# A change to a kernel

A Trainium2 kernel in raw Bass. Each change is traced through the code before it is run; then its result is given, and at the end why.

## The inputs

From the reference program:

~~~python
D_MODEL = 1024
BATCH = 1
SEQ = 256
DEPTH = 1
M_HEADS = 4
M_HEAD_DIM = 128
M_WIDTH = M_HEADS * M_HEAD_DIM
M_CHUNK = 128
CONV_WIDTH = 4
N_HEADS = 8
N_KV_GROUPS = 2
N_REP = N_HEADS // N_KV_GROUPS
N_HEAD_DIM = 64
N_WIDTH = N_HEADS * N_HEAD_DIM
N_KV_WIDTH = N_KV_GROUPS * N_HEAD_DIM
CMP_BLOCK = 32
CMP_STRIDE = 16
CMP_HIDDEN = 2 * N_HEAD_DIM
SEL_BLOCK = 64
SEL_TOPK = 16
WINDOW = 512
NSA_Q_BLOCK = 64
REL_BUCKETS = 32
REL_MAX_DIST = 1024
N_BRANCH = 2
BRANCH_WIDTH = 512
D_FF = -(-8 * D_MODEL // (3 * 256)) * 256
RMS_EPS = 1e-6
BIG = 1e9
IN_SIZES = (M_WIDTH, M_WIDTH, M_WIDTH, M_WIDTH, M_HEADS, M_HEADS,
            N_WIDTH, 6 * N_KV_WIDTH, 3 * N_HEADS, N_BRANCH * D_MODEL)
D_IN_TOTAL = sum(IN_SIZES)
MEM_LEN = 256
EPS = 1e-6
GLA_HEADS = 4
GLA_DK = D_MODEL // 8
GLA_DV = D_MODEL // 4
GLA_GATE_RANK = 16
GLA_GATE_TEMP = 16.0
GLA_CHUNK = 64
DSA_HEADS = 8
DSA_KV_HEADS = 2
DSA_HEAD_DIM = 128
IDX_HEADS = 8
IDX_DIM = 64
IDX_TOPK_MAX = 256
Q_BLOCK = 128
def setup_inputs(seed=0):
    out = dict(first_inputs(seed))
    for name, value in second_inputs(seed + 1).items():
        if name != "x":
            out[name + "_2"] = value
    return out
def setup_inputs(seed=0):
    import zlib
    import numpy as np
    out = dict(_drawn_inputs(seed))
    spreads = {}
    factors = {'g_mlstm_head': 5.229,
     'g_mem_2': 8.0,
     'b_gla_a2_2': 3.368,
     'gla_norm_2': 45.553,
     'dsa_q_norm_2': 38.992,
     'dsa_k_norm_2': 35.07,
     'idx_k_norm_2': 19.335,
     'mem_q_norm_2': 8.0,
     'mem_k_norm_2': 8.0,
     'b_r1_2': 64.0,
     'b_r2_2': 48.096,
     'g_ffn_2': 8.0}
    for name, (base, spread) in spreads.items():
        noise = np.random.default_rng([zlib.crc32(name.encode()), seed]).standard_normal(out[name].shape)
        drawn = base * np.exp(spread * noise) if base else spread * noise
        out[name] = jnp.asarray(drawn.astype(out[name].dtype))
    for name, factor in factors.items():
        out[name] = (out[name] * factor).astype(out[name].dtype)
    return out
~~~

## The kernel

This version passes the check below. Parts that the changes do not touch are left out, as marked.

~~~python
from contextlib import ExitStack
import math
import numpy as np
import concourse.bass as bass
from concourse import mybir
F32 = mybir.dt.float32
F32R = mybir.dt.float32r
ALU = mybir.AluOpType
ACT = mybir.ActivationFunctionType
AX = mybir.AxisListType
P = 128
T = 256
# ... lines 13 to 20 left out
CONV = 4
MH, MD = 4, 128
NH, NG, ND = 8, 2, 64
NREP = NH // NG
CMP_BLOCK, CMP_STRIDE = 32, 16
NCMP = (T - CMP_BLOCK) // CMP_STRIDE + 1
CMP_PAIRS = CMP_BLOCK // 2
# ... lines 28 to 70 left out
def constants():
# ... lines 72 to 75 left out
    after = (i[None, :] > i[:, None]).astype(f)
    t = np.arange(T)
    ends = np.arange(NCMP) * CMP_STRIDE + CMP_BLOCK - 1
    seen = (ends[None, :] <= t[:, None]).astype(f)
    return {
# ... lines 81 to 86 left out
        "c_seen": seen.reshape(TT, P, NCMP).transpose(1, 0, 2).copy(),
# ... lines 88 to 95 left out
    def did(self, *step):
        self.n += 1
        self.plan[step] = self.n
        return self.sem, 1
    def done(self, *step):
        return self.sem, self.plan.get(step, 1)
def program(nc, dram, out, plan):
# ... lines 103 to 114 left out
    ident = sb("ident", [P, P])
# ... lines 116 to 123 left out
    cols = sb("cols", [P, 2, P])
# ... lines 125 to 136 left out
    bank = [ctx.enter_context(nc.psum_tensor(f"bank{b}", [P, 512], F32)) for b in range(8)]
    def place(offset, name, shape, dtype=F32):
        with ExitStack() as into:
            if offset:
                sb("before_" + name, [P, offset // 4], into=into)
            return sb(name, shape, dtype, into=into)
# ... lines 143 to 155 left out
    def col(name, i=0):
        tile, at = ROW[name]
        return cols[:, tile, at + i:at + i + 1]
    KB = 1024
    strip = place(0, "strip", [P, NH, T])
    mixT_hi = place(0, "mixT_hi", [P, KT, T], F32R)
    w_cmp1 = place(8 * KB, "w_cmp1_sb", [P, 2, CMP_PAIRS, P])
    blk = place(24 * KB, "blk", [P, 2, CMP_PAIRS, NG, NCMP])
    cmp_in = place(24 * KB + 3840, "cmp_in", [P, 2, NG, T + 1])
    lg2 = place(8 * KB, "lg2", [P, NREP, T])
    k_tok = place(16 * KB, "k_tok", [P, MH, MD])
    wv = place(18 * KB, "wv", [P, MH, MD + 1])
    c1 = place(18 * KB + 2080, "c1", [P, MH, MD + 1])
    hh = place(18 * KB + 4160, "hh", [P, TT, MH, MD + 1])
    hn = place(18 * KB + 8320, "hn", [P, TT, MH, MD])
    nqT = place(32 * KB, "nqT", [P, 4, T])
    qk_pre = place(36 * KB, "qk_pre", [P, 8, 3 + T])
    ysT_lo = place(36 * KB, "ysT_lo", [P, KT, T], F32R)
    AT = 36 * KB + 8288
    qk = place(AT, "qk", [P, 8, T])
    sig = place(AT + 8 * KB, "sig", [P, 8, T])
    mixT_lo = place(AT + 8 * KB, "mixT_lo", [P, KT, T], F32R)
    AT += 16 * KB
    v1 = place(AT, "v1", [P, TT, MH, MD + 1])
    AT += 4128
    sig_o = place(AT, "sig_o", [P, TT, M_W])
    mix2 = sig_o
    oh_rev = place(AT + 4 * KB, "oh_rev", [BUCKETS + 1, REV])
    rev = place(AT + 4 * KB + 1536, "rev", [NH, REV])
    kT = place(AT + 4 * KB, "kT", [P, 2, NG, T])
    v_sw = place(AT + 8 * KB, "v_sw", [P, TT, 2, N_KV])
    mergeT = place(AT + 10 * KB, "mergeT", [P, 16, T])
    pT = place(AT + 18 * KB, "pT", [P, TT, MH, P])
    yy = place(AT + 22 * KB, "yy", [P, TT, MH, P])
# ... lines 190 to 195 stand in the diff
    sb("below_first", [P, AT // 4], into=first_ctx)
    def one(name, shape, dtype=F32):
        return sb(name, shape, dtype, into=first_ctx)
    rel = one("rel", [BUCKETS + 1, NH])
    seen = one("seen", [P, TT, NCMP])
    w_cmp2k = one("w_cmp2k", [P, 2, ND])
    w_cmp2v = one("w_cmp2v", [P, ND])
    b_small = one("b_small", [P, NSMALL])
    b_vs = one("b_vs", [P, 2, N_KV])
    b_fg = one("b_fg", [P, MH])
    b_conv = one("b_conv", [P, 8])
    gate_in = one("gate_in", [P, TT, NSMALL])
    nsa_gate = one("nsa_gate", [P, TT, 3 * NH])
    fz = one("fz", [P, TT, MH])
    fa = one("fa", [P, TT, MH])
    fe = one("fe", [P, TT, MH])
    lf = one("lf", [P, TT, MH])
    bc = one("bc", [P, 2, TT, MH])
    cc = one("cc", [P, TT, MH])
    cm = one("cm", [P, TT, MH])
    cx = one("cx", [P, MH])
    m1 = one("m1", [P, MH])
    mm = one("mm", [P, TT, MH])
    w_st = one("w_st", [P, 3, MH])
    em = one("em", [P, TT, MH])
# ... lines 221 to 227 stand in the diff
    ec = one("ec", [P, TT, NH, NCMP])
    mc = one("mc", [P, TT, NH])
    sc = one("sc", [P, TT, NH])
    pcT = sig[0:NCMP, :, :].rearrange("p a b -> p (a b)").rearrange("p (t h q) -> p t h q", t=TT, h=NH)
    lg = xn[:, :, :].rearrange("p t (h k) -> p t h k", h=NREP)
    mx = one("mx", [P, 2, NREP])
    sm = one("sm", [P, 2, NREP])
    aT = qk[:, :, :].rearrange("p (b t h) (i q) -> p b t (h i) q", b=2, t=TT, i=2)
    def lg_nsa(u):
        return lg2[:, :, :] if u % 3 == 2 else lg[:, u % 3, :, :]
    first_ctx.close()
    gated = place(0, "gated", [P, 2, T])
    hT = place(2 * KB, "hT", [P, 2, T])
    h_hi, h_lo = (place((4 + 2 * i) * KB, "h_" + n, [P, 2, T], F32R) for i, n in enumerate(("hi", "lo")))
    NSMALL2 = GRANK + IDIM + IH
    R_ = NGRP + NEXP
    small2 = place(8 * KB, "small2", [P, KT, NSMALL2])
    small2_parts = place(8 * KB + 2816, "small2_parts", [P, KT, 2, NSMALL2], F32R)
    small3 = place(8 * KB, "small3", [P, KT, R_])
    EIGHT = [8 * KB + 8448 + 4608 + 8 * KB * i for i in range(11)]
    mem = place(EIGHT[0], "mem", [P, TT, D])
# ... lines 249 to 344 left out
    loads = {n: sem("load_" + n) for n in ("x", "ident", "const", "rows", "rows2", "broadcast", "rel", "small", "cmp", "broadcast2", "rev", "copies", "strip", "twice", "mem", "second",
# ... lines 346 to 352 left out
    setup_pe, setup_vec, setup_act, setup_pool = (count("setup_" + e) for e in ("pe", "vec", "act", "pool"))
    norm_pe, norm_vec, norm_act, norm_pool = (count("norm_" + e) for e in ("pe", "vec", "act", "pool"))
    in1_pe, in1_vec, in1_act = (count("in1_" + e) for e in ("pe", "vec", "act"))
    ml_pe, ml_vec, ml_act, ml_pool = (count("mlstm_" + e) for e in ("pe", "vec", "act", "pool"))
    ns_pe, ns_vec, ns_act, ns_pool = (count("nsa_" + e) for e in ("pe", "vec", "act", "pool"))
# ... lines 358 to 367 left out
    STREAM = [("qk", "w_in", C_MQ, 4), ("nq", "w_in", C_NQ, 2), ("kv", "w_in", C_KV, 3),
              ("vo", "w_in", C_MV, 4), ("merge", "w_in", C_MERGE, 8),
# ... lines 370 to 434 left out
    def high(act, end):
        for s in range(split["hi"], end):
# ... lines 437 to 443 left out
            act.activation(HIGHS[HI_SLOT[s]], RAWS[SLOT[s]], ACT.Copy).then_inc(w_hi_ready, 1)
# ... lines 445 to 451 left out
    def split_hi(act, name, j=0):
        high(act, min(SLAB[name] + j + 1 + HI, SLABS))
    def split_lo(vec, name, j=0):
# ... lines 455 to 476 left out
    def slab_tokens(pe, s, operand, ready=None, steps=None):
# ... lines 478 to 484 left out
    def slabs(pe, name, kind, operand, start=0, end=4, ready=None):
        for j in range(start, end):
            slab_in(pe, SLAB[name] + j)
            kind(pe, SLAB[name] + j, operand, ready if j == start else None).then_inc(slab_used, 1)
    def narrow_parts_hi(act, name, src, parts, *ready):
        for w in ready:
            act.wait_ge(*w)
        act.activation(parts[:, :, 0, :], src[:, :, :], ACT.Copy).then_inc(*norm_act.did("narrow", name))
# ... lines 493 to 528 left out
    def norm_scale(vec, name, src, dst=None):
# ... lines 530 to 533 left out
        for t in range(TT):
            vec.tensor_scalar((xn if dst is None else dst)[:, t, :], src[:, t, :], ss[:, 2 + t:3 + t], None, ALU.mult)\
               .then_inc(*norm_vec.did("scale", name, t))
# ... lines 537 to 547 left out
    def turned(act, name, n, dst, gain):
        for k in range(n):
            act.wait_ge(*norm_pe.done("turn", name, k | 1 if k | 1 < n else k))
            act.activation(dst[:, k, :], bank[4 + k // 2][:, (k % 2) * T:(k % 2 + 1) * T], ACT.Copy,
                           scale=gain(k)).then_inc(*norm_act.did("gain", name, k))
# ... lines 553 to 639 left out
    def attend_act(act, name, rstd, store, meanwhile):
        units = units_of(name)
        def exponents(n):
# ... lines 643 to 645 left out
            for h in range(4):
                src = bank[4 + 2 * n + h // 2][:, (h % 2) * T:(h % 2 + 1) * T] if name == "mem" else lg[:, n % 2, h, 0:K]
                act.activation(lg[:, n % 2, h, 0:K], src, ACT.Exp, bias=smx[:, n % 2, h:h + 1],
                               scale=rstd(tt, g)[:, h:h + 1], accum_out=ssm[:, n % 2, h:h + 1])\
# ... lines 650 to 670 left out
    def norm_gain(act, name, gain, hi):
        act.wait_ge(*setup_vec.done("cols", ROW[gain][0]))
# ... lines 673 to 754 left out
    def units_vec(vec, name, between=None, last=None):
# ... lines 756 to 777 left out
    def row_load(eng, name, src, lo=0, hi=P):
        tile, at = ROW[name]
        n = src.shape[0]
        eng.dma_start(rows[at:at + n, tile, lo:hi], src).then_inc(loads["rows2" if tile else "rows"], 16)
# ... lines 782 to 785 left out
    def _(sp):
        sp.dma_start(x[:, :, :], dram["x"][0].rearrange("(t p) d -> p t d", p=P)).then_inc(loads["x"], 16)
# ... lines 788 to 813 left out
        sp.dma_start(rows[at:at + 3, tile, :], vector_rows(b_in[C_KV:C_KV + 3 * N_KV])).then_inc(loads["rows"], 16)
        sp.dma_start(rows[at + 3:at + 4, tile, :], vector_rows(b_in[C_KV + 4 * N_KV:C_KV + 5 * N_KV]))\
            .then_inc(loads["rows"], 16)
# ... lines 817 to 820 left out
        for name, matrix, c, n in STREAM:
# ... lines 822 to 844 left out
            if name == "kv":
                sp.wait_ge(loads["rev"], 16)
                sp.dma_start(dram["rev_copies"], spread(dram["rev"], (0, P), (1, REV))).then_inc(loads["copies"], 16)
                sp.wait_ge(loads["copies"], 16)
                src = bass.AP(tensor=dram["rev_copies"].tensor, offset=P - 1,
                              ap=[[REV - 1, P], [P * REV, NH], [1, T]])
                sp.dma_start(strip[:, :, :], src).then_inc(loads["strip"], 16)
# ... lines 852 to 858 left out
    def _(pool):
# ... lines 860 to 862 left out
        pool.memset(v1[:, :, :, MD:MD + 1], 1.0).then_inc(*setup_pool.did("ones_v"))
# ... lines 864 to 875 left out
        def load(dst, src, name):
            pool.dma_start(dst, src).then_inc(loads[name], 16)
# ... lines 878 to 886 left out
        for j in range(2):
            load(w_cmp1[:, j, :, :], dram["w_cmp1"][0, j].rearrange("(n p) h -> p n h", p=P), "cmp")
        load(w_cmp2k[:, 0, :], dram["w_cmp2"][0, 0], "cmp")
        load(w_cmp2k[:, 1, :], dram["w_cmp2"][0, 0], "cmp")
        load(w_cmp2v[:, :], dram["w_cmp2"][0, 1], "cmp")
        load(seen[:, :, :], dram["c_seen"], "cmp")
        pool.wait_ge(*setup_vec.done("cols", 0))
        pool.wait_ge(loads["twice"], 16 * 4)
        evicted(pool, SLAB["kv"])
        for j in range(2):
            for g in range(NG):
                blocks = spread(cmp_in[:, j, g, 1:], (2, CMP_PAIRS), (CMP_STRIDE, NCMP))
                tile, at = ROW["pe"]
                pe_cols = along(cols[:, tile, at + CMP_PAIRS * j:at + CMP_PAIRS * (j + 1)], NCMP)
                pool.tensor_tensor(blk[:, j, :, g, :], blocks, pe_cols, ALU.add).then_inc(*ns_pool.did("blk", j, g))
# ... lines 902 to 911 left out
    def _(act):
        def load(dst, src, name):
            act.dma_start(dst, src).then_inc(loads[name], 16)
        load(ident[:, :], dram["c_ident"], "ident")
# ... lines 916 to 919 left out
        norm_square(act, "mix", x, (loads["x"], 16))
# ... lines 921 to 925 left out
        narrow_parts_hi(act, "small1", small1, small1_parts, (loads["small"], 32))
# ... lines 927 to 929 left out
        def qk_out(j):
            slab_out(act, "qk", j)
            for n in range(2):
# ... lines 933 to 935 left out
                act.activation(qk[:, m, :], half(SLAB["qk"] + j, n), ACT.Identity, bias=b_conv[:, m:m + 1],
                               scale=col("conv", 8 * (CONV - 1) + m)).then_inc(*half_read(SLAB["qk"] + j))
            split_hi(act, "qk", j)
        def silu(n):
            act.wait_ge(*ml_vec.done("conv", n))
            act.activation(qk[:, n, :], qk[:, n, :], ACT.Silu).then_inc(*ml_act.did("silu", n))
        act.wait_ge(*ml_vec.done("b_conv"))
        qk_out(0)
        act.wait_ge(*setup_vec.done("rev"))
        load(dram["rev"], rev[:, :], "rev")
        act.wait_ge(*ml_vec.done("fa"))
        act.activation(fe[:, :, :], fa[:, :, :], ACT.Exp, scale=-1.0).then_inc(*ml_act.did("fe"))
        act.wait_ge(*ml_act.done("fe"))
        act.activation(fe[:, :, :], fe[:, :, :], ACT.Ln, bias=1.0).then_inc(*ml_act.did("ln"))
# ... lines 950 to 952 left out
        split_hi(act, "nq", 0)
        split_hi(act, "nq", 1)
        for c in range(TT):
            act.wait_ge(*ml_vec.done("yy", c))
            act.activation(yy[:, c, :, :], yy[:, c, :, :], ACT.Exp, scale=-1.0).then_inc(*ml_act.did("yy", c))
        act.wait_ge(*ml_vec.done("w_st"))
        act.activation(w_st[:, :, :], w_st[:, :, :], ACT.Exp).then_inc(*ml_act.did("w_st"))
        act.wait_ge(*ml_vec.done("em"))
        act.activation(em[:, :, :], em[:, :, :], ACT.Exp, scale=-1.0).then_inc(*ml_act.did("em"))
        slab_out(act, "kv", 0)
        s = SLAB["kv"]
        for j in range(2):
            bias = col("b_kv", j)
            act.activation(cmp_in[0:ND, j, 0, 1:T + 1], half(s, j)[0:ND, :], ACT.Identity, bias=bias[0:ND, :])\
               .then_inc(*in1_act.did("cmp0", j))
            act.activation(cmp_in[ND:P, j, 1, 0:T], half(s, j)[ND:P, :], ACT.Identity, bias=bias[ND:P, :])\
               .then_inc(*half_read(s))
        split_hi(act, "kv", 0)
        slab_out(act, "kv", 1)
        act.wait_ge(loads["rev"], 16)
        s = SLAB["kv"] + 1
        for j in range(2):
            bias = col("b_kv", 2 + j)
            act.activation(kT[0:ND, j, 0, :], half(s, j)[0:ND, :], ACT.Identity, bias=bias[0:ND, :])\
               .then_inc(*in1_act.did("k0", j))
            act.activation(kT[ND:P, j, 1, :], half(s, j)[ND:P, :], ACT.Identity, bias=bias[ND:P, :])\
               .then_inc(*half_read(s))
        evicted(act, SLAB["kv"] + 1)
        for dst, src in ((cmp_in[ND:P, :, 0, 0:T], cmp_in[0:ND, :, 0, 1:T + 1]),
                         (cmp_in[0:ND, :, 1, 1:T + 1], cmp_in[ND:P, :, 1, 0:T]),
                         (kT[ND:P, :, 0, :], kT[0:ND, :, 0, :]), (kT[0:ND, :, 1, :], kT[ND:P, :, 1, :])):
            act.dma_start(dst, src).then_inc(loads["twice"], 16)
        split_hi(act, "kv", 1)
        for n in range(4):
            silu(n)
        split_hi(act, "kv", 2)
# ... lines 989 to 1004 stand in the diff
        for n, b in enumerate((6, 4)):
            act.wait_ge(*ml_pe.done("c1", n))
            act.activation(c1[:, 2 * n:2 * n + 2, :], pair(b), ACT.Copy).then_inc(*ml_act.did("c1", n))
        for c, banks in enumerate(((5, 7), (6, 4))):
            for n, b in enumerate(banks):
                act.wait_ge(*ml_pe.done("num", c, n))
                act.activation(hh[:, c, 2 * n:2 * n + 2, :], pair(b), ACT.Copy).then_inc(*ml_act.did("num", c, n))
        evicted(act, SLAB["vo"] + 3)
        act.activation(sig_o[:, :, :], sig_o[:, :, :], ACT.Sigmoid).then_inc(*ml_act.did("sig_o"))
        def merge_gate(j):
            slab_out(act, "merge", j)
            for n in range(2):
                act.activation(mergeT[:, 2 * j + n, :], half(SLAB["merge"] + j, n), ACT.Identity,
                               bias=col("b_merge", 2 * j + n)).then_inc(*half_read(SLAB["merge"] + j))
            if j < 3:
                split_hi(act, "merge", j)
        merge_gate(0)
        act.wait_ge(*ns_vec.done("lc"))
        act.activation(ec[:, :, :, :], lc[:, :, :, :], ACT.Exp).then_inc(*ns_act.did("ec"))
        merge_gate(1)
        for k in range(4):
            act.wait_ge(*ml_pe.done("yT", k // 2))
            act.activation(ysT_hi[:, k, :], bank[2 + k // 2][:, (k % 2) * T:(k % 2) * T + T], ACT.Copy,
                           scale=col("g_head", k)).then_inc(*ml_act.did("yT", k))
        def compressed_turned(*which):
            for n in which:
                act.wait_ge(*ns_pe.done("pcT", n))
                act.activation(pcT[:, n // 2, (n % 2) * 4:(n % 2) * 4 + 4, :],
                               bank[PC_BANK[n]][0:NCMP, :].rearrange("p (h q) -> p h q", h=4),
                               ACT.Copy).then_inc(*ns_act.did("pcT", n))
        def exponents(u):
            K = (u // 4 + 1) * P
            act.wait_ge(*ns_vec.done("mx", u))
            for n in range(NREP):
                act.activation(lg_nsa(u)[:, n, 0:K], lg_nsa(u)[:, n, 0:K], ACT.Exp, bias=mx[:, u % 2, n:n + 1],
                               accum_out=sm[:, u % 2, n:n + 1])\
                   .then_inc(*(ns_act.did("exp", u) if n == NREP - 1 else ns_act.did("exp_", u, n)))
        exponents(0)
        merge_gate(2)
        for u in range(8):
# ... lines 1045 to 1053 left out
            for kt in range(tt + 1):
                act.wait_ge(*ns_pe.done("aT", u, kt))
                if kt == 0 and u >= 2:
                    act.wait_ge(*ns_pe.done("av", u // 2 - 1))
                act.activation(aT[:, br, kt, :, :], bank[6 + kt][:, :].rearrange("p (h q) -> p h q", h=NREP),
                               ACT.Copy).then_inc(*ns_act.did("aT", u, kt))
            split_hi(act, "merge", FILL.get(u, 2))
            if u in (4, 7):
                t = u // 7
                act.wait_ge(*ns_pe.done("av", 2 * t + 1))
                act.activation(ysT_hi[:, 4:8, t * P:t * P + P],
                               bank[2 + t][:, :].rearrange("p (h q) -> p h q", h=4),
                               ACT.Copy).then_inc(*ns_act.did("yT", t))
# ... lines 1067 to 1071 left out
        for j in range(4):
            if j < 3:
                split_hi(act, "branch", j)
            act.wait_ge(*mix_vec.done("mix", j))
            act.activation(mixT_hi[:, 2 * j:2 * j + 2, :].rearrange("p n t -> p (n t)"), mix2[:, 0, :], ACT.Copy)\
               .then_inc(*mix_act.did("hi", j))
            split_hi(act, "branch", j)
        for j in range(2):
            split_hi(act, "out", j)
# ... lines 1081 to 1089 left out
        def in_ffn(e):
            if e == 2:
                norm_square(act, "mem", mem, (loads["mem"], 16))
                narrow_parts_hi(act, "small2", small2, small2_parts, (loads["narrow"], 32))
        def after_ffn():
            norm_gain(act, "mem", "g_mem", memT_hi)
            for b in (2, 3):
                slab_out(act, "ffn", 3 * (FF // SW) - 1)
                act.activation(x[:, 1, (b % 2) * 512:(b % 2 + 1) * 512], bank[b][:, :], ACT.Copy)\
# ... lines 1099 to 1102 left out
        def mem_out(start, end):
            for j in range(start, end):
                slab_out(act, "memkv", j)
                for t in range(TT):
                    act.activation((mk if j < 4 else mv)[:, t, (j % 4) * SW:(j % 4 + 1) * SW],
                                   half(SLAB["memkv"] + j, t), ACT.Copy).then_inc(*half_read(SLAB["memkv"] + j))
                split_hi(act, "memkv", j)
        def gqk_out(start, end):
            for j in range(start, end):
                slab_out(act, "gqk", j)
                for n in range(2):
                    act.activation(gqk[:, 2 * j + n, :], half(SLAB["gqk"] + j, n), ACT.Copy)\
                       .then_inc(*half_read(SLAB["gqk"] + j))
                split_hi(act, "gqk", j)
        def tokens_out(name, dst, start, end, first=0):
            for j in range(start, end):
                slab_out(act, name, j)
                for t in range(TT):
                    act.activation(dst[:, t, (j - first) * SW:(j - first + 1) * SW], half(SLAB[name] + j, t), ACT.Copy)\
                       .then_inc(*half_read(SLAB[name] + j))
                split_hi(act, name, j)
        def iq_out(j):
            slab_out(act, "iq", j)
            for n in range(2):
                act.activation(iqT[:, 2 * j + n, :], half(SLAB["iq"] + j, n), ACT.Copy)\
                   .then_inc(*half_read(SLAB["iq"] + j))
            split_hi(act, "iq", j)
        def branch_gate(i):
# ... lines 1131 to 1140 left out
            split_hi(act, name)
        def branch_next(i):
            split_hi(act, o_slab(i)[0])
# ... lines 1144 to 1186 left out
        act.activation(lz[:, :, :], lz[:, :, :], ACT.Exp, scale=-1.0).then_inc(*b2_act.did("lz"))
# ... lines 1188 to 1197 left out
        def gate_exponents():
            for t in range(TT):
                act.wait_ge(*b2_pe.done("cum", t))
                act.activation(cum[:, :, t * P:(t + 1) * P], bank[4 + t][:, :].rearrange("p (h q) -> p h q", h=GH),
                               ACT.Copy).then_inc(*b2_act.did("cum", t))
            act.wait_ge(*b2_act.done("cum", 1))
            act.activation(ex[:, :, :], cum[:, :, :], ACT.Exp, scale=1 / GTEMP).then_inc(*b2_act.did("ex", 0))
            act.activation(ki[:, :, :], cum[:, :, :], ACT.Exp, scale=-1 / GTEMP).then_inc(*b2_act.did("ex", 1))
# ... lines 1206 to 1218 left out
        act.activation(ex[:, :, :], cum[:, :, :], ACT.Exp, scale=1 / GTEMP).then_inc(*b2_act.did("ex", 2))
# ... lines 1220 to 1272 left out
        def raw_high(lo, hi):
            act.activation(x_hi[:, :, lo:hi], x[:, :, lo:hi], ACT.Copy).then_inc(*moe_act.did("x_hi", hi))
# ... lines 1275 to 1279 left out
        def raw_turned(j):
            act.wait_ge(*moe_pe.done("turn", j))
            for k in (2 * j, 2 * j + 1):
                act.activation(xT_raw[:, k, :], bank[4 + j][:, (k % 2) * T:(k % 2 + 1) * T], ACT.Copy,
                               scale=col("g_ffn2", k)).then_inc(*moe_act.did("xT", k))
# ... lines 1285 to 1322 left out
        for u in range(NU):
# ... lines 1324 to 1338 left out
            if u == 1:
                for k in range(KT):
                    act.wait_ge(*moe_pe.done("gather_over"))
                    act.activation(xgo[0][:, k, :], bank[6 + k // 4][:, (k % 4) * P:(k % 4 + 1) * P], ACT.Copy,
                                   scale=col("g_ffn2", k)).then_inc(*moe_act.did("over", k))
            if 4 <= u < 4 + NT:
                act.wait_ge(*moe_pe.done("onehotT", u - 4))
                act.activation(onehotT[:, u - 4, :], bank[3][:, 0:T], ACT.Copy).then_inc(*moe_act.did("onehotT", u - 4))
# ... lines 1347 to 1350 left out
    def _(vec):
        tt_, ts_, stt_ = vec.tensor_tensor, vec.tensor_scalar, vec.scalar_tensor_tensor
        def columns(tile):
            vec.wait_ge(*setup_pe.done("cols", tile))
            vec.tensor_copy(cols[:, tile, 0:NROWS[tile]], bank[2 + tile][:, 0:NROWS[tile]])\
               .then_inc(*setup_vec.did("cols", tile))
# ... lines 1357 to 1362 left out
        vec.wait_ge(*setup_vec.done("cols", 0))
        tile, at = ROW["conv"]
        at_b = ROW["b_qk"][1]
        tt_(b_conv[:, :], cols[:, tile, at + 8 * (CONV - 1):at + 8 * CONV], cols[:, tile, at_b:at_b + 8], ALU.mult)\
            .then_inc(*ml_vec.did("b_conv"))
        vec.wait_ge(*in1_pe.done("small"))
        vec.wait_ge(loads["broadcast"], 16 * 3)
# ... lines 1370 to 1380 left out
        vec.tensor_copy(rev[:, :], bank[3][0:NH, 0:REV]).then_inc(*setup_vec.did("rev"))
        def conv(n):
            vec.wait_ge(*in1_act.done("qk_pre", n))
            for j in range(CONV - 1):
                w = cols[:, ROW["conv"][0], ROW["conv"][1] + 8 * j + n:ROW["conv"][1] + 8 * j + n + 1]
# ... lines 1386 to 1394 left out
        vec.wait_ge(*ml_act.done("ln"))
# ... lines 1396 to 1400 left out
        vec.wait_ge(*ml_pe.done("bc"))
# ... lines 1402 to 1409 left out
        for c in range(TT):
            vec.wait_ge(*ml_pe.done("crow", c))
            vec.wait_ge(loads["const"], 16 * 3)
# ... lines 1413 to 1434 left out
        for j in range(2):
            slab_out(vec, "nq", j)
            s = SLAB["nq"] + j
            for n in range(2):
                ts_(nqT[:, 2 * j + n, :], half(s, n), col("b_nq", 2 * j + n), ND ** -0.5,
# ... lines 1440 to 1444 left out
        for c in range(TT):
            vec.wait_ge(*ml_pe.done("mrow", c))
# ... lines 1447 to 1450 left out
        conv(7)
        split_lo(vec, "kv", 0)
        split_lo(vec, "kv", 1)
        vec.wait_ge(loads["broadcast2"], 16 * 3)
        slab_out(vec, "kv", 2)
        s = SLAB["kv"] + 2
        for t in range(TT):
            tt_(v_sw[:, t, :, :], half(s, t).rearrange("p (a n) -> p a n", a=2), b_vs[:, :, :], ALU.add)\
                .then_inc(*half_read(s))
        split_lo(vec, "kv", 2)
        def vo_out(j):
            slab_out(vec, "vo", j)
            s = SLAB["vo"] + j
            for t in range(TT):
                if j < 2:
                    dst = v1[:, t, 2 * j:2 * j + 2, 0:MD]
                    src = half(s, t).rearrange("p (h d) -> p h d", h=2)
                    b = b_vo[:, j * SW:(j + 1) * SW].rearrange("p (h d) -> p h d", h=2)
                else:
                    dst, src = sig_o[:, t, (j - 2) * SW:(j - 1) * SW], half(s, t)
                    b = b_vo[:, j * SW:(j + 1) * SW]
# ... lines 1472 to 1485 stand in the diff
            stt_(pT[:, c, :, :], yy[:, c, :, :], MD ** -0.5, bank[b][:, :].rearrange("p (h j) -> p h j", h=MH),
                 ALU.mult, ALU.mult).then_inc(*ml_vec.did("pT", c))
# ... lines 1488 to 1495 stand in the diff
            for i in range(2):
                h = 2 * n + i
                stt_(hh[:, 1, h, :], bank[b][:, i * (MD + 1):(i + 1) * (MD + 1)], w_st[:, 1, h:h + 1],
                     hh[:, 1, h, :], ALU.mult, ALU.add).then_inc(*ml_vec.did("hh", h))
        vec.wait_ge(*ml_act.done("em"))
        vec.wait_ge(*ml_vec.done("hh", 3))
        for c in range(TT):
            stt_(den[:, c, :], hh[:, c, :, MD], -1.0, hh[:, c, :, MD], ALU.mult, ALU.max).then_inc(*ml_vec.did("abs", c))
            tt_(yy[:, c, :, :], hh[:, c, :, 0:MD], hh[:, c, :, 0:MD], ALU.mult).then_inc(*ml_vec.did("hsq", c))
        vec.wait_ge(*ml_vec.done("abs", 1))
        tt_(den[:, :, :], den[:, :, :], em[:, :, :], ALU.max).then_inc(*ml_vec.did("den", 1))
        for c in range(TT):
            vec.wait_ge(*ml_vec.done("hsq", c))
            vec.tensor_reduce(hss[:, c, :], yy[:, c, :, :], AX.X, ALU.add).then_inc(*ml_vec.did("ssq", c))
        vec.wait_ge(*ml_vec.done("den", 1))
        vec.reciprocal(den[:, :, :], den[:, :, :]).then_inc(*ml_vec.did("rden"))
        vec.wait_ge(*ml_vec.done("rden"))
        vec.wait_ge(*ml_vec.done("ssq", 1))
        stt_(hss[:, :, :], hss[:, :, :], 1.0 / MD, den[:, :, :], ALU.mult, ALU.mult).then_inc(*ml_vec.did("var_"))
        vec.wait_ge(*ml_vec.done("var_"))
        tt_(hss[:, :, :], hss[:, :, :], den[:, :, :], ALU.mult).then_inc(*ml_vec.did("var2"))
# ... lines 1517 to 1520 left out
        tt_(den[:, :, :], den[:, :, :], hss[:, :, :], ALU.mult).then_inc(*ml_vec.did("scale"))
        vec.wait_ge(*ml_vec.done("scale"))
        vec.wait_ge(*ml_act.done("sig_o"))
        for c in range(TT):
            for h in range(MH):
                stt_(hn[:, c, h, :], hh[:, c, h, 0:MD], den[:, c, h:h + 1], sig_o[:, c, h * MD:(h + 1) * MD],
                     ALU.mult, ALU.mult).then_inc(*(ml_vec.did("ym", c) if h == MH - 1 else ml_vec.did("ym_", c, h)))
        def top(u):
            tt, g = u // 4, u // 2 % 2
            K = (tt + 1) * P
            if u >= 3:
                vec.wait_ge(*ns_pe.done("aT", u - 3, (u - 3) // 4))
            if u >= 2:
                vec.wait_ge(*ns_act.done("exp", u - 2))
            vec.wait_ge(*ns_pe.done("lg", u))
            for odd in range(2):
                for i in range(2):
                    n = 2 * odd + i
                    vec.tensor_tensor_reduce(lg_nsa(u)[:, n, 0:K], bank[4 + odd][:, i * K:(i + 1) * K],
                                             strip[:, g * NREP + 2 * i + odd, T - K:T], 1.0, MARK, ALU.add, ALU.max,
                                             mx[:, u % 2, n:n + 1])\
                       .then_inc(*(ns_vec.did("lg", u) if n == 3 else ns_vec.did("lg_", u, n)))
            vec.wait_ge(*ns_vec.done("lg", u))
            ts_(mx[:, u % 2, :], mx[:, u % 2, :], -1.0, None, ALU.mult).then_inc(*ns_vec.did("mx", u))
        vec.wait_ge(loads["strip"], 16)
        vec.wait_ge(*setup_pool.done("unseen"))
        vec.wait_ge(*ns_pe.done("lc"))
        for t in range(TT):
            n, at = CMP_SEEN[t], T - (t + 1) * P + CMP_BLOCK - 1
            for odd in range(2):
                tt_(lc[:, t, odd::2, 0:n],
                    bank[6 + odd][:, t * NREP * NCMP:(t + 1) * NREP * NCMP]
                    .rearrange("p (h c) -> p h c", h=NREP)[:, :, 0:n],
                    strip[:, odd::2, at:at + (n - 1) * CMP_STRIDE + 1:CMP_STRIDE], ALU.add)\
                    .then_inc(*ns_vec.did("lc_", t, odd))
        vec.wait_ge(*ns_vec.done("lc_", 1, 1))
        vec.tensor_reduce(mc[:, :, :], lc[:, :, :, :], AX.X, ALU.max).then_inc(*ns_vec.did("mc"))
        vec.wait_ge(*ns_vec.done("mc"))
        flat = lc[:, :, :, :].rearrange("p t h c -> p (t h) c")
        tt_(flat, flat, along(mc[:, :, :].rearrange("p t h -> p (t h)"), NCMP), ALU.subtract)\
            .then_inc(*ns_vec.did("lc"))
        top(0)
        vec.wait_ge(*ns_act.done("ec"))
        vec.wait_ge(loads["cmp"], 16 * 6)
        for t in range(TT):
            tt_(ec[:, t, :, :], ec[:, t, :, :], spread(seen[:, t, :], (0, NH), (1, NCMP)), ALU.mult)\
                .then_inc(*ns_vec.did("ec_", t))
        vec.wait_ge(*ns_vec.done("ec_", 1))
        vec.tensor_reduce(sc[:, :, :], ec[:, :, :, :], AX.X, ALU.add).then_inc(*ns_vec.did("sc"))
        vec.wait_ge(*ns_vec.done("sc"))
        ts_(sc[:, :, :], sc[:, :, :], 1e-30, None, ALU.max).then_inc(*ns_vec.did("sc1"))
        vec.wait_ge(*ns_vec.done("sc1"))
        vec.reciprocal(sc[:, :, :], sc[:, :, :]).then_inc(*ns_vec.did("sc2"))
        vec.wait_ge(*ns_vec.done("sc2"))
        vec.wait_ge(*ns_act.done("gate"))
        gates = nsa_gate[:, :, :].rearrange("p t (h b) -> p t h b", b=3)
        tt_(sc[:, :, :], sc[:, :, :], gates[:, :, :, 0], ALU.mult).then_inc(*ns_vec.did("sc3"))
        vec.wait_ge(*ns_vec.done("sc3"))
        flat = ec[:, :, :, :].rearrange("p t h c -> p (t h) c")
        tt_(flat, flat, along(sc[:, :, :].rearrange("p t h -> p (t h)"), NCMP), ALU.mult)\
            .then_inc(*ns_vec.did("pc"))
        split_lo(vec, "merge", 1)
        for k in range(4):
            vec.wait_ge(*ml_act.done("yT", k | 1))
            stt_(ysT_lo[:, k, :], bank[2 + k // 2][:, (k % 2) * T:(k % 2) * T + T], col("g_head", k),
                 ysT_hi[:, k, :].bitcast(F32), ALU.mult, ALU.subtract).then_inc(*ml_vec.did("yT", k))
        def nsa_low(tt):
            vec.wait_ge(*ns_act.done("yT", tt))
            tt_(ysT_lo[:, 4:8, tt * P:tt * P + P], bank[2 + tt][:, :].rearrange("p (h q) -> p h q", h=4),
                ysT_hi[:, 4:8, tt * P:tt * P + P].bitcast(F32), ALU.subtract).then_inc(*ns_vec.did("yT", tt))
        for u in range(8):
# ... lines 1592 to 1598 left out
            vec.wait_ge(*ns_act.done("exp", u))
            vec.reciprocal(sm[:, u % 2, :], sm[:, u % 2, :]).then_inc(*ns_vec.did("rs", u))
            vec.wait_ge(*ns_vec.done("rs", u))
            tt_(sm[:, u % 2, :].rearrange("p (o i) -> p o i", o=2), sm[:, u % 2, :].rearrange("p (o i) -> p o i", o=2),
                gates[:, tt, g * NREP:(g + 1) * NREP, 1 + br].rearrange("p (i o) -> p o i", o=2), ALU.mult)\
                .then_inc(*ns_vec.did("gs", u))
            vec.wait_ge(*ns_vec.done("gs", u))
            tt_(l, l, along(sm[:, u % 2, :], K), ALU.mult).then_inc(*ns_vec.did("p", u))
# ... lines 1607 to 1652 left out
        vec.wait_ge(loads["g_fin"], 16)
        for t in range(TT):
            vec.wait_ge(*norm_vec.done("scale", "final", t))
# ... lines 1656 to 1695 left out
        vec.wait_ge(loads["second"], 16 * 5)
# ... lines 1697 to 1896 left out
        vec.wait_ge(loads["router"], 48)
# ... lines 1898 to 1902 left out
        def first_best(value, best_, one):
# ... lines 1904 to 1907 left out
            ins = tt_(one, r_key[:, :, :], along(r_s[:, 7, :], 4), ALU.is_equal)
# ... lines 1909 to 1999 left out
    def _(pe):
        mm_ = pe.matmul
        pe.wait_ge(loads["ident"], 16)
        def columns(tile):
            n = NROWS[tile]
            pe.wait_ge(loads["rows2" if tile else "rows"], 16 * ROW_LOADS[tile])
            pe.transpose(bank[2 + tile][:, 0:n], rows[0:n, tile, :], ident[0:n, 0:n])\
              .then_inc(*setup_pe.did("cols", tile))
        columns(0)
        norm_turn(pe, "mix")
        x_parts = (xT_hi, xT_lo)
        slabs(pe, "qk", slab_rows, x_parts, 0, 1, parted(pe, "mix"))
        narrow_product(pe, "small1", bank[4], small1_parts, x_parts, NSMALL).then_inc(*in1_pe.did("small"))
        pe.wait_ge(loads["rel"], 16 * 3)
        mm_(bank[3][0:NH, 0:REV], rel[:, :], oh_rev[:, :], start=True, stop=True).then_inc(*setup_pe.did("rev"))
        slabs(pe, "qk", slab_rows, x_parts, 1, 2)
        pe.wait_ge(*setup_vec.done("rev"))
        columns(1)
        slabs(pe, "qk", slab_rows, x_parts, 2, 3)
        pe.wait_ge(*setup_pool.done("ones"))
        pe.wait_ge(*ml_vec.done("lf"))
        pe.wait_ge(loads["const"], 16 * 3)
        mm_(bank[4][:, 0:8], tri[:, :], lf[:, :, :].rearrange("p t h -> p (t h)"), start=True, stop=True)
        mm_(bank[4][:, 8:16], ones[:, :], lf[:, :, :].rearrange("p t h -> p (t h)"), start=True, stop=True)\
            .then_inc(*ml_pe.did("bc"))
        slabs(pe, "qk", slab_rows, x_parts, 3, 4)
        pe.wait_ge(*ml_vec.done("cc"))
        for c in range(TT):
            for h in range(MH):
                ins = mm_(bank[5 + c][:, h * P:(h + 1) * P], spread(cc[:, c, h:h + 1], (0, P)), ident[:, :],
                          start=True, stop=True)
            ins.then_inc(*ml_pe.did("crow", c))
        slabs(pe, "nq", slab_rows, x_parts, 0, 2)
        pe.wait_ge(*ml_vec.done("mm", 1))
        for c in range(TT):
            pe.wait_ge(*ml_vec.done("masked", c))
            for h in range(MH):
                ins = mm_(bank[5 + c][:, h * P:(h + 1) * P], spread(mm[:, c, h:h + 1], (0, P)), ident[:, :],
                          start=True, stop=True)
            ins.then_inc(*ml_pe.did("mrow", c))
# ... lines 2040 to 2075 stand in the diff
        for n, b in enumerate((6, 4)):
            for i in range(2):
                ins = mm_(bank[b][:, i * E1:(i + 1) * E1], k_tok[:, 2 * n + i, :], wv[:, 2 * n + i, :],
                          start=True, stop=True)
            ins.then_inc(*ml_pe.did("c1", n))
        for c, banks in enumerate(((5, 7), (6, 4))):
            for n, b in enumerate(banks):
                if c:
                    pe.wait_ge(*ml_act.done("c1", n))
                for i in range(2):
                    h = 2 * n + i
                    ins = mm_(bank[b][:, i * E1:(i + 1) * E1], pT[:, c, h, :], v1[:, c, h, :], start=True, stop=True)
                ins.then_inc(*ml_pe.did("num", c, n))
        for n, b in enumerate((5, 7)):
            pe.wait_ge(*ml_act.done("num", 0, n))
            for i in range(2):
                h = 2 * n + i
                ins = mm_(bank[b][:, i * E1:(i + 1) * E1], qk[:, h, P:T], c1[:, h, :], start=True, stop=True)
            ins.then_inc(*ml_pe.did("inter", n))
        slabs(pe, "merge", slab_rows, x_parts, 0, 1)
        pe.wait_ge(*ml_act.done("num", 1, 1))
        pe.wait_ge(*ml_vec.done("hh", 3))
        evicted(pe, SLAB["nq"] + 1)
        for t in range(TT):
            for h in range(NH):
                lo, at = ND * (h % 2), (t * NREP + h // 2) * NCMP
                ins = mm_(bank[6 + h % 2][:, at:at + NCMP], nqT[lo:lo + ND, h // 2, t * P:(t + 1) * P],
                          kcT[lo:lo + ND, (h // NREP) * NCMP:(h // NREP + 1) * NCMP], start=True, stop=True)
        ins.then_inc(*ns_pe.did("lc"))
        slabs(pe, "merge", slab_rows, x_parts, 1, 2)
        pe.wait_ge(*ml_vec.done("ym", 1))
        for k in range(4):
            for t in range(TT):
                at = (k % 2) * T + t * P
                ins = pe.transpose(bank[2 + k // 2][:, at:at + P], hn[:, t, k, :], ident[:, :])
            if k % 2:
                ins.then_inc(*ml_pe.did("yT", k // 2))
        pe.wait_ge(loads["twice"], 16 * 4)
        evicted(pe, SLAB["kv"] + 2)
        def compressed_turn(*which):
            pe.wait_ge(*ns_vec.done("pc"))
            for n in which:
                if n == 3:
                    pe.wait_ge(*ml_vec.done("yT", 3))
                if n == 2:
                    pe.wait_ge(*ns_act.done("pcT", 0))
                for i in range(4):
                    ins = pe.transpose(bank[PC_BANK[n]][0:NCMP, i * P:(i + 1) * P],
                                       ec[:, n // 2, (n % 2) * 4 + i, :], ident[:, :])
                ins.then_inc(*ns_pe.did("pcT", n))
        def logits(u):
            tt, g, br = u // 4, u // 2 % 2, u % 2
            K = (tt + 1) * P
            if u:
                pe.wait_ge(*ns_vec.done("lg", u - 1))
            for i in range(2):
                for odd in range(2):
                    h = g * NREP + 2 * i + odd
                    ins = mm_(bank[4 + odd][:, i * K:(i + 1) * K],
                              nqT[odd * ND:(odd + 1) * ND, h // 2, tt * P:(tt + 1) * P],
                              kT[odd * ND:(odd + 1) * ND, br, g, 0:K], start=True, stop=True)
            ins.then_inc(*ns_pe.did("lg", u))
        def values(n):
            tt, g = n // 2, n % 2
            pe.wait_ge(*ns_act.done("pcT", 2 * tt + 1))
            pe.wait_ge(*ns_act.done("aT", 2 * n + 1, tt))
            if n == 0:
                pe.wait_ge(*ml_vec.done("yT", 3))
            dst = [bank[2 + tt][odd * ND:(odd + 1) * ND, g * T:(g + 1) * T] for odd in range(2)]
            for odd in range(2):
                mm_(dst[odd], vc[:, g, :], pcT[:, tt, g * NREP + odd:(g + 1) * NREP:2, :], start=True, stop=False)
            for b in range(2):
                for kt in range(tt + 1):
                    for odd in range(2):
                        ins = mm_(dst[odd], v_sw[:, kt, b, g * ND:(g + 1) * ND],
                                  aT[:, b, kt, 2 * odd:2 * odd + 2, :], start=False, stop=(b == 1 and kt == tt))
            ins.then_inc(*ns_pe.did("av", n))
# ... lines 2153 to 2166 left out
        slabs(pe, "merge", slab_rows, x_parts, 2, 3)
        for u in range(8):
# ... lines 2169 to 2171 left out
            else:
                pe.wait_ge(*ns_vec.done("lg", u))
# ... lines 2174 to 2177 left out
            if u in FILL:
                slabs(pe, "merge", slab_rows, x_parts, FILL[u], FILL[u] + 1)
# ... lines 2180 to 2183 left out
            pe.wait_ge(*ns_vec.done("p", u))
            for kt in range(tt + 1):
                if u == 0:
                    pe.wait_ge(*ns_act.done("pcT", 1))
                elif kt <= (u - 1) // 4:
                    pe.wait_ge(*ns_act.done("aT", u - 1, kt))
                elif u == 4:
                    pe.wait_ge(*ns_act.done("pcT", 2))
                for i in range(NREP):
                    ins = pe.transpose(bank[6 + kt][:, i * P:(i + 1) * P], lg_nsa(u)[:, i, kt * P:(kt + 1) * P],
                                       ident[:, :])
                ins.then_inc(*ns_pe.did("aT", u, kt))
        values(3)
        pe.wait_ge(*ns_vec.done("yT", 1))
# ... lines 2198 to 2203 left out
        for steps in (early, [(0, 6), (0, 7)] + [(1, k) for k in range(KT)]):
            for s in (SLAB["out"], SLAB["out"] + 1):
                if steps is early:
                    slab_in(pe, s)
                ins = slab_tokens(pe, s, (mixT_hi, mixT_lo), lambda k: pe.wait_ge(*mix_vec.done("low", k // 2)), steps)
                if steps is not early:
                    ins.then_inc(slab_used, 1)
        slabs(pe, "out", slab_tokens, (mixT_hi, mixT_lo), 2, 4)
        norm_turn(pe, "ffn")
        units_pe(pe, "ffn", parted(pe, "ffn"),
                 lambda: turn(pe, "mem", mem, KT, norm_vec.done("scale", "mem", TT - 1)))
# ... lines 2215 to 2221 left out
        narrow_product(pe, "small2", bank[2], small2_parts, x_parts, NSMALL2).then_inc(*b2_pe.did("narrow"))
# ... lines 2223 to 2232 left out
        pe.wait_ge(loads["second"], 16 * 5)
# ... lines 2234 to 2354 left out
        for steps in (early, [(0, 6), (0, 7)] + [(1, k) for k in range(KT)]):
            for s in (SLAB["out2"], SLAB["out2"] + 1):
                if steps is early:
                    slab_in(pe, s)
                ins = slab_tokens(pe, s, (merged_hi, merged_lo), lambda k: pe.wait_ge(*b2_vec.done("merged_lo", k // 2)),
# ... lines 2360 to 2380 left out
        pe.wait_ge(loads["router"], 48)
# ... lines 2382 to 2483 left out
def kernel(**inputs):
# ... lines 2485 to 2489 left out
    for _ in range(2):
# ... lines 2491 to 2493 left out
        dram["rev"] = nc.dram_tensor("rev_rows", [NH, REV], F32, kind="Internal").ap()
# ... lines 2495 to 2499 left out
~~~

## The check

Each version is built for the chip and then run in the instruction-level simulator with its race detector on. The run must end, and the outputs must be finite and agree with the reference within bounds. A version can fail by a data race, a semaphore race, a deadlock, NaN or inf, wrong values, a read of memory that it has not written, or a refusal by the build. The simulator fills memory that was never written with NaN and refuses most reads of bytes that still belong to an earlier tile. The race detector takes semaphore waits and drains, with what follows from them, as order. Queue order serves between TensorE's matmuls and transposes, except in the row-tile case below; on another engine it does not order a compute instruction's write after an earlier compute instruction's read, whatever the distance. It also counts as data races, when nothing orders them, two engines on one PSUM bank and 32-partition quadrant, reads included; two matmuls from different row tiles of one tiling mode into one bank and quadrant; and two Pool instructions in which different Q7 cores both read or both write the same 16 partitions, the cores being counted from each operand's start partition. A wait on an engine's compute instruction covers its earlier compute instructions. Most reads of SBUF or PSUM bytes last written under another tensor's name are refused, padding included.

## Change 1, to the kernel above

~~~diff
--- before.py
+++ after.py
@@ -190,6 +190,8 @@
     b_vo = place(AT + 26 * KB, "b_vo", [P, 2 * M_W])
     ysT_hi = place(AT + 26 * KB, "ysT_hi", [P, KT, T], F32R)
     NSMALL = 8 + 3 * NH
+    hid_s = place(AT + 30 * KB, "hid_s", [NG * NCMP, 2, P])
+    hid_t = place(AT + 31 * KB, "hid_t", [NG * NCMP, 2, P])
     small1 = place(AT + 34 * KB, "small1", [P, KT, NSMALL])
     small1_parts = place(AT + 35 * KB, "small1_parts", [P, KT, 2, NSMALL], F32R)
     AT += 37 * KB
@@ -221,7 +223,6 @@
     den = one("den", [P, TT, MH])
     hss = one("hss", [P, TT, MH])
     hid = one("hid", [P, 2, NG * NCMP])
-    hid_s = one("hid_s", [P, 2, NG * NCMP])
     kcT = one("kcT", [P, NG * NCMP])
     vc = one("vc", [NCMP, NG, ND])
     lc = one("lc", [P, TT, NH, NCMP])
@@ -989,16 +990,16 @@
         for n in range(4, 8):
             silu(n)
         split_hi(act, "vo", 0)
+        split_hi(act, "vo", 1)
+        act.wait_ge(*ml_pe.done("k_tok"))
+        act.activation(k_tok[:, :, :], bank[5][:, :].rearrange("p (h d) -> p h d", h=MH),
+                       ACT.Copy, scale=MD ** -0.5).then_inc(*ml_act.did("k_tok"))
         act.wait_ge(*ns_pe.done("hid"))
-        act.activation(hid_s[:, :, :], bank[4][:, 0:2 * NG * NCMP].rearrange("p (j n) -> p j n", j=2),
+        act.activation(hid_s[:, :, :], bank[3][0:NG * NCMP, 0:2 * P].rearrange("p (j n) -> p j n", j=2),
                        ACT.Sigmoid).then_inc(*ns_act.did("hid_s"))
         act.wait_ge(*in1_vec.done("gate_in"))
         act.activation(nsa_gate[:, :, :], gate_in[:, :, 8:32], ACT.Sigmoid).then_inc(*ns_act.did("gate"))
-        split_hi(act, "vo", 1)
         split_hi(act, "vo", 2)
-        act.wait_ge(*ml_pe.done("k_tok"))
-        act.activation(k_tok[:, :, :], bank[5][:, :].rearrange("p (h d) -> p h d", h=MH),
-                       ACT.Copy, scale=MD ** -0.5).then_inc(*ml_act.did("k_tok"))
         split_hi(act, "vo", 3)
         def pair(b):
             return bank[b][:, 0:2 * (MD + 1)].rearrange("p (h d) -> p h d", h=2)
@@ -1472,14 +1473,7 @@
                 tt_(dst, src, b, ALU.add).then_inc(*half_read(s))
             split_lo(vec, "vo", j)
         vo_out(0)
-        vec.wait_ge(*ns_act.done("hid_s"))
-        tt_(hid[:, :, :], hid_s[:, :, :], bank[4][:, 0:2 * NG * NCMP].rearrange("p (j n) -> p j n", j=2), ALU.mult)\
-            .then_inc(*ns_vec.did("hid"))
         vo_out(1)
-        vec.wait_ge(*ns_pe.done("kcT"))
-        vec.tensor_copy(kcT[:, :], bank[5][:, 0:NG * NCMP]).then_inc(*ns_vec.did("kcT"))
-        vec.tensor_copy(vc[:, :, :], bank[5][0:NCMP, 128:128 + NG * ND].rearrange("p (g d) -> p g d", g=NG))\
-           .then_inc(*ns_vec.did("vc"))
         for c, b in enumerate((4, 7)):
             vec.wait_ge(*ml_act.done("yy", c))
             vec.wait_ge(*ml_pe.done("st", c))
@@ -1488,8 +1482,18 @@
         vec.wait_ge(*ml_act.done("w_st"))
         evicted(vec, SLAB["vo"] + 1)
         tt_(wv[:, :, :], v1[:, 0, :, :], along(w_st[:, 0, :], MD + 1), ALU.mult).then_inc(*ml_vec.did("wv"))
+        vec.wait_ge(*ns_act.done("hid_s"))
+        tt_(hid_t[:, :, :], hid_s[:, :, :], bank[3][0:NG * NCMP, 0:2 * P].rearrange("p (j n) -> p j n", j=2), ALU.mult)\
+            .then_inc(*ns_vec.did("hid_t"))
         vo_out(2)
+        vec.wait_ge(*ns_pe.done("hidT"))
+        vec.tensor_copy(hid[:, :, :], bank[2][:, 0:2 * NG * NCMP].rearrange("p (j n) -> p j n", j=2))\
+           .then_inc(*ns_vec.did("hid"))
         vo_out(3)
+        vec.wait_ge(*ns_pe.done("kcT"))
+        vec.tensor_copy(kcT[:, :], bank[3][:, 0:NG * NCMP]).then_inc(*ns_vec.did("kcT"))
+        vec.tensor_copy(vc[:, :, :], bank[3][0:NCMP, 128:128 + NG * ND].rearrange("p (g d) -> p g d", g=NG))\
+           .then_inc(*ns_vec.did("vc"))
         for n, b in enumerate((5, 7)):
             vec.wait_ge(*ml_pe.done("inter", n))
             vec.wait_ge(*ml_act.done("num", 1, n))
@@ -2040,36 +2044,40 @@
         slabs(pe, "kv", slab_rows, x_parts, 0, 2)
         slabs(pe, "kv", slab_tokens, x_parts, 2, 3)
         slabs(pe, "vo", slab_tokens, x_parts, 0, 1)
-        pe.wait_ge(loads["cmp"], 16 * 6)
-        pe.wait_ge(*ns_pool.done("blk", 1, 1))
+        slabs(pe, "vo", slab_tokens, x_parts, 1, 2)
         pe.wait_ge(*ml_vec.done("bc"))
-        for j in range(2):
-            for n in range(CMP_PAIRS):
-                ins = mm_(bank[4][:, j * NG * NCMP:(j + 1) * NG * NCMP], w_cmp1[:, j, n, :],
-                          blk[:, j, n, :, :].rearrange("p g c -> p (g c)"),
-                          start=(n == 0), stop=(n == CMP_PAIRS - 1))
-        ins.then_inc(*ns_pe.did("hid"))
-        slabs(pe, "vo", slab_tokens, x_parts, 1, 2)
-        pe.wait_ge(*ns_vec.done("hid"))
         pe.wait_ge(*ml_vec.done("yy", 1))
-        mm_(bank[5][:, 0:NG * NCMP], w_cmp2k[:, :, :].rearrange("p a d -> p (a d)"), hid[:, 0, :],
-            start=True, stop=True)
-        for g in range(NG):
-            ins = mm_(bank[5][0:NCMP, 128 + g * ND:128 + (g + 1) * ND], hid[:, 1, g * NCMP:(g + 1) * NCMP],
-                      w_cmp2v[:, :], start=True, stop=True)
-        ins.then_inc(*ns_pe.did("kcT"))
         pe.wait_ge(*ml_act.done("silu", 7))
         for c, b in enumerate((4, 7)):
             for h in range(MH):
                 ins = mm_(bank[b][:, h * P:(h + 1) * P], qk[:, 4 + h, c * P:(c + 1) * P], qk[:, h, c * P:(c + 1) * P],
                           start=True, stop=True)
             ins.then_inc(*ml_pe.did("st", c))
-        slabs(pe, "vo", slab_tokens, x_parts, 2, 3)
-        pe.wait_ge(*ns_vec.done("vc"))
         for h in range(MH):
             ins = pe.transpose(bank[5][:, h * P:(h + 1) * P], qk[:, 4 + h, 0:P], ident[:, :])
         ins.then_inc(*ml_pe.did("k_tok"))
+        pe.wait_ge(loads["cmp"], 16 * 6)
+        pe.wait_ge(*ns_pool.done("blk", 1, 1))
+        pe.wait_ge(*setup_vec.done("cols", 1))
+        for j in range(2):
+            for n in range(CMP_PAIRS):
+                ins = mm_(bank[3][0:NG * NCMP, j * P:(j + 1) * P], blk[:, j, n, :, :].rearrange("p g c -> p (g c)"),
+                          w_cmp1[:, j, n, :], start=(n == 0), stop=(n == CMP_PAIRS - 1))
+        ins.then_inc(*ns_pe.did("hid"))
+        slabs(pe, "vo", slab_tokens, x_parts, 2, 3)
+        pe.wait_ge(*ns_vec.done("hid_t"))
+        for j in range(2):
+            ins = pe.transpose(bank[2][:, j * NG * NCMP:(j + 1) * NG * NCMP], hid_t[:, j, :],
+                               ident[0:NG * NCMP, 0:NG * NCMP])
+        ins.then_inc(*ns_pe.did("hidT"))
         slabs(pe, "vo", slab_tokens, x_parts, 3, 4)
+        pe.wait_ge(*ns_vec.done("hid"))
+        mm_(bank[3][:, 0:NG * NCMP], w_cmp2k[:, :, :].rearrange("p a d -> p (a d)"), hid[:, 0, :],
+            start=True, stop=True)
+        for g in range(NG):
+            ins = mm_(bank[3][0:NCMP, 128 + g * ND:128 + (g + 1) * ND], hid[:, 1, g * NCMP:(g + 1) * NCMP],
+                      w_cmp2v[:, :], start=True, stop=True)
+        ins.then_inc(*ns_pe.did("kcT"))
         pe.wait_ge(*ml_act.done("k_tok"))
         pe.wait_ge(*ml_vec.done("wv"))
         E1 = MD + 1
~~~

### Trace

**Step 1. Hunks in order.**
- Layout: `hid_s` becomes `[NG*NCMP, 2, P]` at AT+30 KB; new `hid_t` of the same shape at AT+31 KB.
- `one("hid_s", ...)` goes.
- ACT: `split_hi(act, "vo", 1)` and the `k_tok` evacuation now precede the wait on `ns_pe` "hid"; `hid_s` reads bank 3.
- Vector: the old hid, kcT and vc block goes; `hid_t` comes after `wv`, `hid` after `vo_out(2)`, and kcT/vc after `vo_out(3)`, from banks 3, 2 and 3.
- TensorE: vo slab 1, the `st` products and the `k_tok` transposes now come before the compression product, which is turned round into bank 3; two transposes go into bank 2; kcT/vc go into bank 3.

**Step 2. Shapes of the new operands.** NCMP = (256-32)/16+1 = 15, so NG*NCMP = 30. The product takes `blk[:, j, n, :, :]`, [128, 30], as stationary and `w_cmp1[:, j, n, :]`, [128, 128], as moving, giving [30, 128] in `bank[3][0:30, j*128:...]`. That is the transpose of the old result. Sigmoid and multiply are elementwise, so `hid_t` holds the old `hid` transposed. The transposes of [30, 128] with `ident[0:30, 0:30]` give [128, 30] at columns 0 and 30 of bank 2, and `hid` copies 60 columns as [2, 30]. Values and legality hold.

**Step 3. Accumulation in bank 3.** Group j=0 ends at n=15 before j=1 starts. The start of j=1 clears bits and leaves data, as the Trainium skill's PSUM page states, and j=0 takes no further addition. The later kcT and vc products all start fresh on disjoint columns. This closes.

**Step 4. Reuse of banks 2 and 3.** Bank 3 last held `columns(1)`; `pe.wait_ge(*setup_vec.done("cols", 1))` covers its reader and the earlier `rev` copy. The bank 2 transposes follow a wait on "hid_t", which covers the earlier Vector copy `cols` 0. The kcT write into bank 3 follows `ns_vec.done("hid")`; Vector's `hid` comes after its `hid_t`, which itself waited for ACT's `hid_s`. Both readers of bank 3 are therefore finished. Which banks the slabs use is not shown.

**Step 5. Removed TensorE waits.** `ns_vec` "hid" stood before `st` in bank 4, and "vc" before `k_tok` in bank 5. Those banks no longer hold compression data. The kept waits "bc" and "yy" 1 cover the remaining printed tenants, the same ones that guarded the old compression products there. Bank conflicts from this removal are closed. Ordering in SBUF that these waits carried is a separate question, taken in steps 7 to 9.

**Step 6. New SBUF places.** `b_vo` is 2*512*4 = 4 KB, at AT+26 to 30 KB. `hid_s` and `hid_t` are 2*128*4 = 1 KB each, at 30–31 and 31–32 KB. `small1` begins at 34 KB. `ysT_hi`, 8 KB from 26 KB, overlaps them: its slices k=4 and 5 are at 30–32 KB. ACT writes those only after waiting for `ns_pe` "av", far behind the hidT transposes in TensorE's order, and those waited for the reader of `hid_s`. Each name is written before its first read. This closes.

**Step 7. What does the moved `k_tok` write cover?** All `place` calls shown share a base, with the offset filled by `before_`.
- `w_cmp1 = place(8 * KB, ..., [P, 2, CMP_PAIRS, P])` is 2*16*128*4 = 16 KB: bytes 8–24 KB. Half j=0 is 8–16 KB and half j=1 is 16–24 KB.
- `k_tok = place(16 * KB, ..., [P, MH, MD])` is 2 KB: 16–18 KB, exactly `w_cmp1[:, 1, 0:4, :]`.
- `wv` from 18 KB is 4*129*4 = 2064 bytes, which covers `w_cmp1[:, 1, 4:8, :]` and 16 bytes of row 8.

Before the change, TensorE issued the hid product before the `k_tok` transposes, and ACT waited for "hid" as well. Every write to this region came after the last read of `w_cmp1`.

**Step 8. Is the write still held back?** The new ACT order is `act.wait_ge(*ml_pe.done("k_tok"))`, then `act.activation(k_tok[:, :, :], ...)`, and only then `act.wait_ge(*ns_pe.done("hid"))`. In TensorE's program the "k_tok" increment is on transposes that precede the 32 compression matmuls. The wait covers earlier TensorE work and nothing later. TensorE then waits for `loads["cmp"]`, `blk` and `cols`, none of which concerns `k_tok`. Its 17th matmul reads `w_cmp1[:, 1, 0, :]` at 16 KB with no order against ACT's write. The write can land first, so the weights are replaced, or during the reads. No printed line closes this.

**Step 9. Is `wv` held back?** Vector issues `tt_(wv...)` after `yy`, `st`, `w_st` and the eviction of vo 1; `hid_s` is waited for only afterwards. "st" precedes the compression product on TensorE. So `wv` also writes `w_cmp1[:, 1, 4:9]` unordered with the reads at n = 4 to 8. This is a second race of the same kind.

**Step 10. The load of `w_cmp1`.** The Pool queue loads `w_cmp1` on `loads["cmp"]`. ACT formerly reached `k_tok` only after TensorE had waited for 96 on that semaphore. Now TensorE signals "k_tok" before `pe.wait_ge(loads["cmp"], 16 * 6)`, and no printed wait puts the DMA's landing before ACT's write. That write is thus unordered with the DMA's write too, unless a left-out line waits on it.

**Step 11. Deadlock.** TensorE runs vo 0, vo 1, st, k_tok, hid, vo 2, hidT, vo 3, kcT. Vector runs vo_out(0), vo_out(1), pT, wv, hid_t, vo_out(2), hid, vo_out(3), kcT. ACT gives `split_hi` for vo 1 before `k_tok`. Each wait names something earlier in the other queues, so no cycle appears. `kcT` is ready before "lc" through "hh" 3.

**Step 12. Weighing.** The overlap at 16–18 KB is certain from the sizes, and the missing order holds on every schedule. The race should be reported at ACT's `k_tok` write or at TensorE's read of `w_cmp1[:, 1, 0:4, :]`, with `wv` as a second case. Were the write to land first, the read would also meet bytes of another tensor (G), and wrong values would follow. The unordered access is the more fundamental fault and likely comes first. The forecast is a data race.

Verdict before the run: it fails with a data race (chance of passing: 3 in 100).

### Result

The version failed with a data race.

~~~text
RaceCondition: Single-core race (core 0)
WRITE(k_tok) without proper synchronization with prior op WRITE(w_cmp1_sb) that updates load_cmp to 32, but this WRITE only waited on load_cmp >= 0. The prior op is SDMA packets on SWDGE queue 0 (qPoolDynamic) engines 0,1,2,3,4,5,6,7,8,9,10,11,12,13,14,15 (#18 on engine 0).
Prior Instruction I-500 :  PL DMACopy out=[dt.float32@w_cmp1_sb_set+2048:[[4096, 128], [128, 16], [1, 128]]] in=[dt.float32@in_w_cmp1_set+262144:[[128, 128], [16384, 16], [1, 128]]] queue=qPoolDynamic mode=Copy oob_is_err=True cce_op=AluOpType.bypass single_packet=False ant_dge_precooked=False  update:S[load_cmp]+=16
Current Instruction I-680 : ACT Activation wait:S[mlstm_pe]>=8 out=[dt.float32@k_tok_set:[[512, 128], [1, 512]]] in=[dt.float32@bank5_set:[[512, 128], [1, 512]], 0, 0.08838834764831845, 0] func=ActivationFunctionType.Copy  update:S[mlstm_act]++1
~~~

## Trying a fix

Step 10 found the reported pair: I-680 writes `k_tok` after only `mlstm_pe` >= 8, while I-500 loads `w_cmp1[:, 1]` and raises `load_cmp` to 32. Steps 8 and 9 give the reads still open. Both `k_tok` and `wv` must therefore wait for "hid".

~~~diff
--- before.py
+++ after.py
@@ -993,7 +993,7 @@
         split_hi(act, "vo", 1)
         act.wait_ge(*ml_pe.done("k_tok"))
+        act.wait_ge(*ns_pe.done("hid"))
         act.activation(k_tok[:, :, :], bank[5][:, :].rearrange("p (h d) -> p h d", h=MH),
                        ACT.Copy, scale=MD ** -0.5).then_inc(*ml_act.did("k_tok"))
-        act.wait_ge(*ns_pe.done("hid"))
         act.activation(hid_s[:, :, :], bank[3][0:NG * NCMP, 0:2 * P].rearrange("p (j n) -> p j n", j=2),
                        ACT.Sigmoid).then_inc(*ns_act.did("hid_s"))
@@ -1482,4 +1482,5 @@
         vec.wait_ge(*ml_act.done("w_st"))
         evicted(vec, SLAB["vo"] + 1)
+        vec.wait_ge(*ns_pe.done("hid"))
         tt_(wv[:, :, :], v1[:, 0, :, :], along(w_st[:, 0, :], MD + 1), ALU.mult).then_inc(*ml_vec.did("wv"))
         vec.wait_ge(*ns_act.done("hid_s"))
~~~

"hid" follows TensorE's wait for `load_cmp` 96 and its last read of `w_cmp1`, so both writes come after load and reads. TensorE reaches "hid" without needing `k_tok` or `wv`, so the waits close no cycle. No space or count changes. The remaining risk is a fault hidden behind this one, in bank 2 or 3 or at AT+30 KB, where left-out lines could matter; a pass is likely. Chance of passing: 85 in 100.

The patched version passed the check.

The run confirms that the moved ACT wait and the added Vector wait are together enough for the check; the patched version was not run on a chip. The patch cures the fault: TensorE signals "hid" after the load's full count and the last read of `w_cmp1`. No run tested the `wv` hunk alone. Given up is the overlap of both writes with the compression product; TensorE's new order stays. Placing `k_tok` and `wv` on bytes free at that time would also remove this overlap; that was not run.

## Why change 1 failed

The rule is that a wait carries only what the signalling engine had waited for and done by that signal. It follows from the check's wording: waits "with what follows from them" count as order, and a wait on an engine's compute instruction covers its earlier compute instructions. Before the change, TensorE's wait for the whole "cmp" load and the hid product preceded the transposes, and ACT also waited for "hid".

A chip is exposed too: by the Trainium skill (pages "Trainium Architecture — The Big Picture" and "DMA: Bandwidth & Descriptors"), engines run independently and only a DMA's full semaphore count says its data has landed. A late load would overwrite `k_tok`, and an early `k_tok` write would corrupt weights still to be read. How often that happens is not run.

The trace in hindsight. The forecast was right. Steps 7, 8 and 10 decided it, and the message names step 10's pair, the DMA's write against ACT's write. Step 12 expected the report at "ACT's `k_tok` write or at TensorE's read", and the first of these is the place. Step 9's `wv` race follows from the code but is not in the message; the patched version makes `wv` wait for "hid", so it lacks that fault. Step 4 left the banks of the slabs open, and the patched version passed with the banks unchanged. Step 10 allowed for a left-out wait; the message settles that there was none.

To carry over. When a product is moved later in a queue, list every buffer placed over its operands' bytes, and check that each later writer of those buffers is still ordered, by a wait or by what follows from one, after both the operand's load and the operand's last read.
